# Moving conditioning-weight pieces off one gate chunk per layer, and splitting the relative-position preparation of the first block's FFN into two stages

A Trainium2 kernel in raw Bass, reviewed for correctness before it was run.

## The reference

~~~python
import math
import jax, jax.numpy as jnp
from jax import lax
import numpy as np
import jax
import jax.numpy as jnp
D_MODEL = 1024
BATCH = 1
SEQ = 256
DEPTH = 2
HEAD_DIM = 64
D_ATTN = D_MODEL // 2
ATTN_HEADS = D_ATTN // HEAD_DIM
Q_BLOCK = 128
D_CONV = D_MODEL // 4
CONV_K = 3
D_POOL = D_MODEL // 4
POOL_WINDOWS = (2, 4, 8, 16)
POOL_GROUPS = len(POOL_WINDOWS)
POOL_GROUP_DIM = D_POOL // POOL_GROUPS
POOL_OUT_DIM = D_MODEL // POOL_GROUPS
N_BRANCHES = 3
D_FF = -(-8 * D_MODEL // (3 * 256)) * 256
EPS = 1e-6
IN_SIZES = (D_ATTN, D_ATTN, D_ATTN, ATTN_HEADS, D_CONV, D_CONV, D_CONV, D_POOL, N_BRANCHES * D_MODEL)
D_IN = sum(IN_SIZES)
IN_SPLITS = tuple(int(v) for v in np.cumsum(IN_SIZES)[:-1])
def rmsnorm(x, g):
    xf = x.astype(jnp.float32)
    y = xf * lax.rsqrt(jnp.mean(xf * xf, axis=-1, keepdims=True) + EPS)
    return (y * g.astype(jnp.float32)).astype(x.dtype)
def forgetting_attention(q, k, v, logf):
    S = q.shape[2]
    c = jnp.cumsum(logf, axis=-1)
    scale = HEAD_DIM ** -0.5
    outs = []
    for i in range(S // Q_BLOCK):
        q0, q1 = i * Q_BLOCK, (i + 1) * Q_BLOCK
        qb = q[:, :, q0:q1]
        kb = k[:, :, :q1]
        vb = v[:, :, :q1]
        logits = jnp.einsum('bhqd,bhkd->bhqk', qb, kb, preferred_element_type=jnp.float32) * scale
        logits = logits + (c[:, :, q0:q1, None] - c[:, :, None, :q1])
        causal = (q0 + jnp.arange(Q_BLOCK))[:, None] >= jnp.arange(q1)[None, :]
        logits = jnp.where(causal, logits, -jnp.inf)
        p = jax.nn.softmax(logits, axis=-1)
        outs.append(jnp.einsum('bhqk,bhkd->bhqd', p.astype(vb.dtype), vb))
    return jnp.concatenate(outs, axis=2)
def short_conv_mixer(u, b_gate, c_gate, w):
    S = u.shape[1]
    z = c_gate * u
    zp = jnp.pad(z, ((0, 0), (CONV_K - 1, 0), (0, 0)))
    conv = w[0] * zp[:, 0:S]
    for j in range(1, CONV_K):
        conv = conv + w[j] * zp[:, j:j + S]
    return b_gate * conv
def pooling_mixer(u, w_grp, scale):
    Bsz, S, _ = u.shape
    uf = u.astype(jnp.float32)
    cs = jnp.cumsum(uf, axis=1)
    t = jnp.arange(S, dtype=jnp.float32)
    groups = []
    for g, w in enumerate(POOL_WINDOWS):
        sl = slice(g * POOL_GROUP_DIM, (g + 1) * POOL_GROUP_DIM)
        csg = cs[:, :, sl]
        lagged = jnp.pad(csg[:, :S - w], ((0, 0), (w, 0), (0, 0)))
        counts = jnp.minimum(t + 1.0, float(w))[None, :, None]
        groups.append((csg - lagged) / counts - uf[:, :, sl])
    d = jnp.stack(groups, axis=2).astype(u.dtype)
    out = jnp.einsum('bsgc,gcd->bsgd', d, w_grp).reshape(Bsz, S, D_MODEL)
    return out * scale
def first_inputs(seed: int = 0) -> dict:
    key = jax.random.key(seed)
    ks = jax.random.split(key, 16)
    nrm = lambda k, shape, fan_in: jax.random.normal(k, shape, jnp.float32) * (fan_in ** -0.5)
    return {
        "x": jax.random.normal(ks[0], (BATCH, SEQ, D_MODEL), jnp.float32),
        "norm_mix_g": 1.0 + 0.02 * jax.random.normal(ks[1], (DEPTH, D_MODEL), jnp.float32),
        "w_in": nrm(ks[2], (DEPTH, D_MODEL, D_IN), D_MODEL),
        "forget_b": jax.random.uniform(ks[3], (DEPTH, ATTN_HEADS), jnp.float32, 2.0, 5.0),
        "q_norm_g": 1.0 + 0.02 * jax.random.normal(ks[4], (DEPTH, HEAD_DIM), jnp.float32),
        "k_norm_g": 1.0 + 0.02 * jax.random.normal(ks[5], (DEPTH, HEAD_DIM), jnp.float32),
        "w_attn_out": nrm(ks[6], (DEPTH, D_ATTN, D_MODEL), D_ATTN),
        "conv_w": nrm(ks[7], (DEPTH, CONV_K, D_CONV), CONV_K),
        "w_conv_out": nrm(ks[8], (DEPTH, D_CONV, D_MODEL), D_CONV),
        "pool_w": nrm(ks[9], (DEPTH, POOL_GROUPS, POOL_GROUP_DIM, POOL_OUT_DIM), POOL_GROUP_DIM),
        "pool_scale": 1.0 + 0.1 * jax.random.normal(ks[10], (DEPTH, D_MODEL), jnp.float32),
        "w_o": nrm(ks[11], (DEPTH, D_MODEL, D_MODEL), D_MODEL),
        "norm_ffn_g": 1.0 + 0.02 * jax.random.normal(ks[12], (DEPTH, D_MODEL), jnp.float32),
        "w_ffn_in": nrm(ks[13], (DEPTH, D_MODEL, 2 * D_FF), D_MODEL),
        "w_ffn_out": nrm(ks[14], (DEPTH, D_FF, D_MODEL), D_FF),
    }
def first_block(x, norm_mix_g, w_in, forget_b, q_norm_g, k_norm_g, w_attn_out, conv_w,
              w_conv_out, pool_w, pool_scale, w_o, norm_ffn_g, w_ffn_in, w_ffn_out):
    Bsz, S, _ = x.shape
    def heads(t):
        return t.reshape(Bsz, S, ATTN_HEADS, HEAD_DIM).transpose(0, 2, 1, 3)
    for l in range(DEPTH):
        h = rmsnorm(x, norm_mix_g[l])
        proj = h @ w_in[l]
        q, k, v, f_logit, cx, cb, cc, px, gate_logit = jnp.split(proj, IN_SPLITS, axis=-1)
        qh = rmsnorm(heads(q), q_norm_g[l])
        kh = rmsnorm(heads(k), k_norm_g[l])
        vh = heads(v)
        logf = jax.nn.log_sigmoid((f_logit + forget_b[l]).astype(jnp.float32)).transpose(0, 2, 1)
        a = forgetting_attention(qh, kh, vh, logf).transpose(0, 2, 1, 3).reshape(Bsz, S, D_ATTN)
        y_attn = a @ w_attn_out[l]
        y_conv = short_conv_mixer(cx, cb, cc, conv_w[l]) @ w_conv_out[l]
        y_pool = pooling_mixer(px, pool_w[l], pool_scale[l])
        g = jax.nn.sigmoid(gate_logit).reshape(Bsz, S, N_BRANCHES, D_MODEL)
        merged = g[:, :, 0] * y_attn + g[:, :, 1] * y_conv + g[:, :, 2] * y_pool
        x = x + merged @ w_o[l]
        h = rmsnorm(x, norm_ffn_g[l])
        gt, up = jnp.split(h @ w_ffn_in[l], 2, axis=-1)
        x = x + (jax.nn.silu(gt) * up) @ w_ffn_out[l]
    return x
N_MIXERS = 2
N_MLA_LAYERS = (DEPTH + 1) // 2
N_DIL_LAYERS = DEPTH // 2
MLA_HEADS = 16
MLA_NOPE = 64
MLA_ROPE = 32
MLA_QK = MLA_NOPE + MLA_ROPE
MLA_V = 64
Q_LORA = 3 * D_MODEL // 8
KV_LORA = D_MODEL // 4
MLA_IN = Q_LORA + KV_LORA + MLA_ROPE
ROPE_THETA = 10000.0
DIL_GROUPS = ((128, 1), (512, 4), (2048, 16))
N_DIL_GROUPS = len(DIL_GROUPS)
DIL_HEADS = 16
DIL_HEAD_DIM = 64
DIL_IN = N_DIL_GROUPS * 3 * DIL_HEADS * DIL_HEAD_DIM
N_BUCKETS = 32
MAX_DISTANCE = 1024
D_FF_2 = 4 * D_MODEL
N_MOD = 6
def rms_norm(x, g):
    xf = x.astype(jnp.float32)
    y = xf * lax.rsqrt(jnp.mean(xf * xf, axis=-1, keepdims=True) + EPS)
    return (y * g.astype(jnp.float32)).astype(x.dtype)
def rope(x, pos):
    half = x.shape[-1] // 2
    inv = 1.0 / (ROPE_THETA ** (jnp.arange(half, dtype=jnp.float32) / half))
    ang = pos.astype(jnp.float32)[..., None] * inv
    ang = ang.reshape(ang.shape[:2] + (1,) * (x.ndim - 3) + (half,))
    cos, sin = jnp.cos(ang), jnp.sin(ang)
    x1 = x[..., :half].astype(jnp.float32)
    x2 = x[..., half:].astype(jnp.float32)
    out = jnp.concatenate([x1 * cos - x2 * sin, x2 * cos + x1 * sin], axis=-1)
    return out.astype(x.dtype)
def t5_bucket(rel):
    nb = N_BUCKETS // 2
    max_exact = nb // 2
    ret = jnp.where(rel > 0, nb, 0)
    n = jnp.abs(rel)
    nf = jnp.maximum(n, 1).astype(jnp.float32)
    large = max_exact + (jnp.log(nf / max_exact) / math.log(MAX_DISTANCE / max_exact)
                         * (nb - max_exact)).astype(jnp.int32)
    large = jnp.minimum(large, nb - 1)
    return ret + jnp.where(n < max_exact, n, large)
def dense_attention(q, k, v, scale):
    B, S, H, Dk = q.shape
    nq = S // Q_BLOCK
    qb = jnp.moveaxis(q.reshape(B, nq, Q_BLOCK, H, Dk), 1, 0)
    def block(qi):
        s = jnp.einsum('bqhd,bkhd->bhqk', qi, k, preferred_element_type=jnp.float32) * scale
        p = jax.nn.softmax(s, axis=-1).astype(v.dtype)
        return jnp.einsum('bhqk,bkhd->bqhd', p, v)
    o = lax.map(block, qb)
    return jnp.moveaxis(o, 0, 1).reshape(B, S, H, v.shape[-1])
def mla_mixer(h, pos, w_in, g_qa, w_qb, g_kva, w_kvb, g_q, g_k, w_o):
    B, S, _ = h.shape
    proj = h @ w_in
    q_lat = proj[..., :Q_LORA]
    kv_lat = proj[..., Q_LORA:Q_LORA + KV_LORA]
    k_rope = rope(proj[..., Q_LORA + KV_LORA:], pos)
    q = (rms_norm(q_lat, g_qa) @ w_qb).reshape(B, S, MLA_HEADS, MLA_QK)
    kv = (rms_norm(kv_lat, g_kva) @ w_kvb).reshape(B, S, MLA_HEADS, MLA_NOPE + MLA_V)
    q = jnp.concatenate([q[..., :MLA_NOPE], rope(q[..., MLA_NOPE:], pos)], axis=-1)
    k = jnp.concatenate([kv[..., :MLA_NOPE],
                         jnp.broadcast_to(k_rope[:, :, None, :], (B, S, MLA_HEADS, MLA_ROPE))],
                        axis=-1)
    v = kv[..., MLA_NOPE:]
    q = rms_norm(q, g_q)
    k = rms_norm(k, g_k)
    o = dense_attention(q, k, v, MLA_QK ** -0.5)
    return o.reshape(B, S, MLA_HEADS * MLA_V) @ w_o
def _to_residues(t, dilation):
    B, S = t.shape[:2]
    L = S // dilation
    t = t.reshape((B, L, dilation) + t.shape[2:])
    t = jnp.moveaxis(t, 2, 1)
    return t.reshape((B * dilation, L) + t.shape[3:])
def _from_residues(t, batch, dilation):
    L = t.shape[1]
    t = t.reshape((batch, dilation, L) + t.shape[2:])
    t = jnp.moveaxis(t, 1, 2)
    return t.reshape((batch, L * dilation) + t.shape[3:])
def dilated_group(q, k, v, pos, bias_table, window, dilation):
    B, S, H, Dh = q.shape
    half = window // (2 * dilation)
    blk = half
    L = S // dilation
    nb = -(-L // blk)
    Lp = nb * blk
    padq = Lp - L
    N = B * dilation
    qr, kr, vr, pr = (_to_residues(t, dilation) for t in (q, k, v, pos))
    qb = jnp.pad(qr, ((0, 0), (0, padq), (0, 0), (0, 0))).reshape(N, nb, blk, H, Dh)
    def key_blocks(t):
        pad = [(0, 0), (blk, padq + blk)] + [(0, 0)] * (t.ndim - 2)
        t = jnp.pad(t, pad).reshape((N, nb + 2, blk) + t.shape[2:])
        return jnp.concatenate([t[:, :-2], t[:, 1:-1], t[:, 2:]], axis=2)
    kb, vb, pk = key_blocks(kr), key_blocks(vr), key_blocks(pr)
    pq = jnp.pad(pr, ((0, 0), (0, padq))).reshape(N, nb, blk)
    qi = jnp.arange(nb)[:, None] * blk + jnp.arange(blk)[None, :]
    ki = jnp.arange(nb)[:, None] * blk - blk + jnp.arange(3 * blk)[None, :]
    valid = ((ki[:, None, :] >= 0) & (ki[:, None, :] < L)
             & (jnp.abs(qi[:, :, None] - ki[:, None, :]) <= half))
    bucket = t5_bucket(pk[:, :, None, :] - pq[:, :, :, None])
    bias = jnp.moveaxis(bias_table[bucket], -1, 2).astype(jnp.float32)
    s = jnp.einsum('nbqhd,nbkhd->nbhqk', qb, kb,
                   preferred_element_type=jnp.float32) * (DIL_HEAD_DIM ** -0.5) + bias
    s = jnp.where(valid[None, :, None], s, -jnp.inf)
    lse = jax.nn.logsumexp(s, axis=-1)
    p = jnp.exp(s - lse[..., None]).astype(v.dtype)
    o = jnp.einsum('nbhqk,nbkhd->nbqhd', p, vb).reshape(N, Lp, H, Dh)[:, :L]
    lse = jnp.moveaxis(lse, 2, 3).reshape(N, Lp, H)[:, :L]
    return _from_residues(o, B, dilation), _from_residues(lse, B, dilation)
def dilated_mixer(h, pos, w_in, g_q, g_k, rel_bias, w_o):
    B, S, _ = h.shape
    proj = (h @ w_in).reshape(B, S, N_DIL_GROUPS, 3, DIL_HEADS, DIL_HEAD_DIM)
    outs, lses = [], []
    for gi, (window, dilation) in enumerate(DIL_GROUPS):
        q = rms_norm(proj[:, :, gi, 0], g_q[gi])
        k = rms_norm(proj[:, :, gi, 1], g_k[gi])
        v = proj[:, :, gi, 2]
        table = rel_bias[:, gi * DIL_HEADS:(gi + 1) * DIL_HEADS]
        o, lse = dilated_group(q, k, v, pos, table, window, dilation)
        outs.append(o)
        lses.append(lse)
    o_all = jnp.stack(outs, axis=0)
    wts = jax.nn.softmax(jnp.stack(lses, axis=0), axis=0)
    o = jnp.einsum('gbsh,gbshd->bshd', wts.astype(o_all.dtype), o_all)
    return o.reshape(B, S, DIL_HEADS * DIL_HEAD_DIM) @ w_o
def second_inputs(seed: int = 0) -> dict:
    key = jax.random.key(seed)
    ks = jax.random.split(key, 24)
    f32 = jnp.float32
    nrm = lambda k, shape, s: jax.random.normal(k, shape, f32) * s
    gain = lambda k, shape: 1.0 + 0.05 * jax.random.normal(k, shape, f32)
    D = D_MODEL
    return {
        "x": nrm(ks[0], (BATCH, SEQ, D), 1.0),
        "c": nrm(ks[1], (BATCH, D), 1.0),
        "positions": jnp.broadcast_to(jnp.arange(SEQ, dtype=jnp.int32), (BATCH, SEQ)),
        "ada_w": nrm(ks[2], (DEPTH, D, N_MOD * D), 0.5 * D ** -0.5),
        "ada_b": nrm(ks[3], (DEPTH, N_MOD * D), 0.02),
        "norm_mix": gain(ks[4], (DEPTH, D)),
        "norm_mlp": gain(ks[5], (DEPTH, D)),
        "mlp_w1": nrm(ks[6], (DEPTH, D, D_FF_2), D ** -0.5),
        "mlp_w2": nrm(ks[7], (DEPTH, D_FF_2, D), D_FF_2 ** -0.5),
        "mla_w_in": nrm(ks[8], (N_MLA_LAYERS, D, MLA_IN), D ** -0.5),
        "mla_g_qa": gain(ks[9], (N_MLA_LAYERS, Q_LORA)),
        "mla_w_qb": nrm(ks[10], (N_MLA_LAYERS, Q_LORA, MLA_HEADS * MLA_QK), Q_LORA ** -0.5),
        "mla_g_kva": gain(ks[11], (N_MLA_LAYERS, KV_LORA)),
        "mla_w_kvb": nrm(ks[12], (N_MLA_LAYERS, KV_LORA, MLA_HEADS * (MLA_NOPE + MLA_V)), KV_LORA ** -0.5),
        "mla_g_q": gain(ks[13], (N_MLA_LAYERS, MLA_QK)),
        "mla_g_k": gain(ks[14], (N_MLA_LAYERS, MLA_QK)),
        "mla_w_o": nrm(ks[15], (N_MLA_LAYERS, MLA_HEADS * MLA_V, D), (MLA_HEADS * MLA_V) ** -0.5),
        "dil_w_in": nrm(ks[16], (N_DIL_LAYERS, D, DIL_IN), D ** -0.5),
        "dil_g_q": gain(ks[17], (N_DIL_LAYERS, N_DIL_GROUPS, DIL_HEAD_DIM)),
        "dil_g_k": gain(ks[18], (N_DIL_LAYERS, N_DIL_GROUPS, DIL_HEAD_DIM)),
        "dil_w_o": nrm(ks[19], (N_DIL_LAYERS, DIL_HEADS * DIL_HEAD_DIM, D), (DIL_HEADS * DIL_HEAD_DIM) ** -0.5),
        "rel_bias": nrm(ks[20], (N_BUCKETS, N_DIL_GROUPS * DIL_HEADS), 0.3),
    }
def second_block(x, c, positions, ada_w, ada_b, norm_mix, norm_mlp, mlp_w1, mlp_w2,
              mla_w_in, mla_g_qa, mla_w_qb, mla_g_kva, mla_w_kvb, mla_g_q, mla_g_k, mla_w_o,
              dil_w_in, dil_g_q, dil_g_k, dil_w_o, rel_bias):
    B, S, D = x.shape
    cond = jax.nn.silu(c)
    for i in range(DEPTH):
        mod = (cond @ ada_w[i] + ada_b[i]).reshape(B, N_MOD, D)
        shift1, scale1, gate1 = mod[:, 0, None, :], mod[:, 1, None, :], mod[:, 2, None, :]
        shift2, scale2, gate2 = mod[:, 3, None, :], mod[:, 4, None, :], mod[:, 5, None, :]
        h = rms_norm(x, norm_mix[i]) * (1 + scale1) + shift1
        j = i // N_MIXERS
        if i % N_MIXERS == 0:
            y = mla_mixer(h, positions, mla_w_in[j], mla_g_qa[j], mla_w_qb[j], mla_g_kva[j],
                          mla_w_kvb[j], mla_g_q[j], mla_g_k[j], mla_w_o[j])
        else:
            y = dilated_mixer(h, positions, dil_w_in[j], dil_g_q[j], dil_g_k[j], rel_bias, dil_w_o[j])
        x = x + gate1 * y
        h = rms_norm(x, norm_mlp[i]) * (1 + scale2) + shift2
        x = x + gate2 * (jnp.square(jax.nn.relu(h @ mlp_w1[i])) @ mlp_w2[i])
    return x
def setup_inputs(seed=0):
    out = dict(first_inputs(seed))
    for name, value in second_inputs(seed + 1).items():
        if name != "x":
            out[name + "_2"] = value
    return out
def reference(
    x, norm_mix_g, w_in, forget_b, q_norm_g, k_norm_g, w_attn_out, conv_w, w_conv_out, pool_w,
    pool_scale, w_o, norm_ffn_g, w_ffn_in, w_ffn_out, c_2, positions_2, ada_w_2, ada_b_2,
    norm_mix_2, norm_mlp_2, mlp_w1_2, mlp_w2_2, mla_w_in_2, mla_g_qa_2, mla_w_qb_2, mla_g_kva_2,
    mla_w_kvb_2, mla_g_q_2, mla_g_k_2, mla_w_o_2, dil_w_in_2, dil_g_q_2, dil_g_k_2, dil_w_o_2,
    rel_bias_2,
):
    x = first_block(
        x, norm_mix_g, w_in, forget_b, q_norm_g, k_norm_g, w_attn_out, conv_w, w_conv_out,
        pool_w, pool_scale, w_o, norm_ffn_g, w_ffn_in, w_ffn_out,
    )
    return second_block(
        x, c_2, positions_2, ada_w_2, ada_b_2, norm_mix_2, norm_mlp_2, mlp_w1_2, mlp_w2_2,
        mla_w_in_2, mla_g_qa_2, mla_w_qb_2, mla_g_kva_2, mla_w_kvb_2, mla_g_q_2, mla_g_k_2,
        mla_w_o_2, dil_w_in_2, dil_g_q_2, dil_g_k_2, dil_w_o_2, rel_bias_2,
    )
_drawn_inputs = setup_inputs
def setup_inputs(seed=0):
    import zlib
    import numpy as np
    out = dict(_drawn_inputs(seed))
    spreads = {}
    factors = {'q_norm_g': 8.0,
     'k_norm_g': 8.0,
     'norm_ffn_g': 3.127,
     'norm_mix_2': 8.0,
     'norm_mlp_2': 2.954,
     'mla_g_qa_2': 8.0,
     'mla_w_qb_2': 3.361,
     'mla_g_kva_2': 8.0,
     'mla_g_q_2': 8.0,
     'mla_g_k_2': 8.0,
     'dil_g_q_2': 8.0,
     'dil_g_k_2': 8.0,
     'rel_bias_2': 8.0}
    for name, (base, spread) in spreads.items():
        noise = np.random.default_rng([zlib.crc32(name.encode()), seed]).standard_normal(out[name].shape)
        drawn = base * np.exp(spread * noise) if base else spread * noise
        out[name] = jnp.asarray(drawn.astype(out[name].dtype))
    for name, factor in factors.items():
        out[name] = (out[name] * factor).astype(out[name].dtype)
    return out
~~~

## The kernel before

This version passed the check below.

Parts that the change does not touch are left out, as marked.

~~~python
from contextlib import ExitStack
import concourse.bass as bass
from concourse import mybir
F32 = mybir.dt.float32
F32R = mybir.dt.float32r
BF16 = mybir.dt.bfloat16
I32 = mybir.dt.int32
ALU = mybir.AluOpType
ACT = mybir.ActivationFunctionType
AX = mybir.AxisListType.X
P = 128
S = 256
TT = S // P
D = 1024
DK = D // P
DEPTH = 2
EPS = 1e-6
H1, HD = 8, 64
DA = H1 * HD
DC = D // 4
FF1 = 2816
NF1 = FF1 // 256
FF2 = 4 * D
NF2 = FF2 // 256
MH, MQK, MNOPE, MROPE = 16, 96, 64, 32
QL, KVL = 384, 256
HG = 4
DH = 16
NG = 3
HB = 4
F_AT = 3 * DA
CX_AT = F_AT + H1
CB_AT, CC_AT, PX_AT, G_AT = CX_AT + DC, CX_AT + 2 * DC, CX_AT + 3 * DC, CX_AT + 4 * DC
POOL_WINDOWS = (2, 4, 8, 16)
PAD = 16
DIL = ((128, 1), (512, 4), (2048, 16))
NEG = -1e30
RAW = 3
SPL = 3
WB, AB = 3, 5
AR = 3
NP_ADA = 24
NU = S // 8
NR = 102
BW = 4 * P
_FAR = [15, 27, 50, 91, 166, 305, 559]
# ... lines 47 to 54 left out
def host_constants():
# ... lines 56 to 71 left out
    c["freq"] = np.tile((1.0 / (10000.0 ** (np.arange(half, dtype=np.float32) / half))).astype(np.float32), (P, 1))
# ... lines 73 to 83 left out
def block_pair(nc, ins, out):
    A = ins
    with ExitStack() as ctx:
        def sem(name):
            return ctx.enter_context(nc.semaphore(name))
        def sb(name, shape, dt=F32, at=None):
            return (at or ctx).enter_context(nc.sbuf_tensor(name, shape, dt))
        bias_dram = nc.dram_tensor("head_bias", (TT, P, DH, BW), F32, kind="Internal").ap()
        sums_dram = nc.dram_tensor("forget_sums", (DEPTH, H1, S), F32, kind="Internal").ap()
# ... lines 93 to 105 left out
        NA_ROWS, NB_ROWS = 97, 108
# ... lines 107 to 125 left out
        C_QA, C_KVA = 92, 95
# ... lines 127 to 208 left out
        bank = [ctx.enter_context(nc.psum_tensor(f"bank{i}", [P, 512], F32)) for i in range(WB + AB)]
# ... lines 210 to 220 left out
        s_first, s_second = sem("first_block_low_ready"), sem("second_block_ready")
        s_half = [sem(n) for n in ("first_chunk_half_arrived", "first_half_high_ready", "first_half_low_ready")]
        s_hhi, s_hlo, s_xn2 = sem("h_high_ready"), sem("h_low_ready"), sem("x_upper_half_normed")
        s_sq = sem("head_squares_ready")
        s_z, s_zt, s_cum = sem("forget_logit_ready"), sem("forget_softplus_ready"), sem("forget_sum_ready")
        s_cv, s_cvhi, s_cvlo = sem("conv_ready"), sem("conv_high_ready"), sem("conv_low_ready")
        s_pd = sem("pool_ready")
        s_nmax, s_exp, s_rz = sem("row_max_ready"), sem("exp_ready"), sem("row_sum_inverted")
        s_athi = sem("attn_high_ready")
        s_hidhi, s_hidlo = sem("hidden_high_ready"), sem("hidden_low_ready")
        s_ada = [sem(f"ada_arrived{i}") for i in range(AR)]
        s_adaused, s_csil, s_cload = sem("ada_piece_used"), sem("cond_ready"), sem("cond_loaded")
        s_bin, s_g = sem("bias_inputs_loaded"), sem("steps_built")
        s_bout, s_bld = sem("bias_stored"), [sem(f"bias_loaded{i}") for i in range(4)]
        s_bst, s_pn = sem("bias_staged"), sem("probabilities_normed")
        s_pn1, s_pnm = sem("forgetting_probabilities_normed"), sem("latent_probabilities_normed")
        s_mods, s_kn, s_kev = sem("mods_ready"), sem("keys_normed"), sem("keys_evacuated")
        s_sqq, s_sqk = sem("query_squares_ready"), sem("key_squares_ready")
        s_poolw, s_freq = sem("pool_weights_loaded"), sem("frequencies_loaded")
        s_final, s_latss, s_hn = sem("result_ready"), sem("latent_squares_summed"), sem("head_squares_summed")
        s_roped, s_krope, s_hid32 = sem("queries_rotated"), sem("shared_keys_rotated"), sem("hidden_ready")
        s_sumq, s_sumk = sem("query_squares_summed"), sem("key_squares_summed")
        s_x2, s_mg, s_scaled = sem("x_updated"), sem("branches_merged"), sem("weights_gated")
        s_ypused = sem("pool_branch_gated")
        s_dc, s_ac, s_pc = sem("vector_step"), sem("scalar_step"), sem("pool_step")
        s_out = sem("out_stored")
        chunks, chunk_at, names = [], {}, []
        def chunk(name, src):
            chunk_at[name] = len(chunks)
            names.append(name)
            chunks.append(src)
        DIL_ORDER = ((0, 0), (0, 1), (1, 0), (1, 1), (2, 0), (2, 1), (0, 2), (1, 2), (2, 2))
        BRANCH_ORDER = (8, 9, 10, 11, 4, 5, 6, 7, None, 0, 1, 2, 3)
        def kmajor(w, c0, n):
            return w[:, c0:c0 + n].rearrange("(k p) n -> p k n", p=P)
        for l in range(DEPTH):
            w_in = A["w_in"][l]
            for n, c0 in (("Q", 0), ("K", DA), ("V", 2 * DA)):
                for c in range(2):
                    chunk((n, l, c), kmajor(w_in, c0 + 256 * c, 256))
            for n, c0 in (("PX", PX_AT), ("CX", CX_AT), ("CC", CC_AT), ("CB", CB_AT)):
                chunk((n, l), kmajor(w_in, c0, 256))
            for c in BRANCH_ORDER:
                if c is None:
                    chunk(("CO", l), kmajor(A["w_conv_out"][l], 0, D))
                else:
                    chunk(("G", l, c), kmajor(w_in, G_AT + 256 * c, 256))
            for c in range(2):
                chunk(("AO", l, c), kmajor(A["w_attn_out"][l], 512 * c, 512))
            for c in range(4):
                chunk(("WO", l, c), kmajor(A["w_o"][l], 256 * c, 256))
            for c in range(NF1 + 1):
                if c < NF1:
                    chunk(("GT", l, c), kmajor(A["w_ffn_in"][l], 256 * c, 256))
                    chunk(("UP", l, c), kmajor(A["w_ffn_in"][l], FF1 + 256 * c, 256))
                if c:
                    chunk(("DN", l, c - 1), kmajor(A["w_ffn_out"][l][256 * (c - 1):256 * c, :], 0, D))
        for i in range(DEPTH):
            if i == 0:
                for c in range(3):
                    chunk(("LI", c), kmajor(A["mla_w_in_2"][0], 256 * c, min(256, 672 - 256 * c)))
                for n, c in (("QB", 0), ("KV", 0), ("QB", 1), ("QB", 2), ("KV", 1), ("QB", 3)):
                    if n == "QB":
                        chunk((n, c), kmajor(A["mla_w_qb_2"][0], 384 * c, 384))
                    else:
                        chunk((n, c), kmajor(A["mla_w_kvb_2"][0], D * c, D))
                for c in range(4):
                    chunk(("MO", 0, c), kmajor(A["mla_w_o_2"][0], 256 * c, 256))
            else:
                for j in range(4):
                    for g, n in DIL_ORDER:
                        chunk(("D", j, g, n), kmajor(A["dil_w_in_2"][0], (3 * g + n) * D + 256 * j, 256))
                for c in range(4):
                    chunk(("MO", 1, c), kmajor(A["dil_w_o_2"][0][256 * c:256 * c + 256, :], 0, D))
            for c in range(NF2 + 1):
                if c < NF2:
                    chunk(("M1", i, c), kmajor(A["mlp_w1_2"][i], 256 * c, 256))
                if c:
                    chunk(("M2", i, c - 1), kmajor(A["mlp_w2_2"][i][256 * (c - 1):256 * c, :], 0, D))
        NEAR_NORM = (("M1", 0, 0), ("M1", 0, 1), ("D", 0, 0, 0), ("D", 0, 0, 1), ("D", 0, 1, 0))
        ada_after = {}
        for c, name in enumerate(names):
            behind_norm = name[0] == "GT" and name[2] == 0 or name in NEAR_NORM
            wanted = name[0] in ("PX", "CX", "CC", "CB", "G", "CO", "GT", "D") or name[:2] == ("M1", 0) \
                or name[0] == "UP" and name[2] in (5, 8)
            wanted = wanted and not behind_norm
            if wanted and len(ada_after) < 4 * NP_ADA:
                ada_after[c] = len(ada_after)
        assert len(ada_after) == 4 * NP_ADA
        def view(buf, c):
            kk, n = chunks[c].shape[1:]
            return buf[:, 0:kk * n].rearrange("p (k n) -> p k n", k=kk)
        h_done, n_pairs = {}, 0
        for name, k in ((("nrm", 0), 4), (("mg", 0), 4), (("nrm", 1), 4), (("nrm", 2), 4), (("mg", 1), 4),
                        (("nrm", 3), 4), (("nrm", 4), 4), (("lat",), 3), (("nrm", 5), 4), (("nrm", 6), 4),
                        (("nrm", 7), 4)):
            n_pairs += k
            h_done[name] = n_pairs
        X2 = {("MO", 0): 0, ("M2", 0): 3, ("MO", 1): 7}
        RSTD_OF = (0, 6, 8, 14, 16, 28, 30, 56)
        TURN_EARLY = {e: (0, 1, 2, 3, 4, 5, 6, 7) if e == 0 else (0, 1, 3, 4, 5, 6, 7) if e in (1, 3) else
                      (3, 4, 5, 6, 7) if e == 5 else (0, 3, 4, 5) if e == 7 else (0, 1, 2, 3, 4, 5) for e in range(8)}
        def low_done(e, kp):
            return h_done[("nrm", e)] - DK // 2 + kp + 1
        COLS, BIN, BOUT = 16 * 3, 16 * 7, 16 * 2
        jobs, chunk_done = {}, {}
        def strided(ap):
            return ap.rearrange("p (c b a) -> p a b c", a=4, b=4)
        def classed(ap):
            return ap.rearrange("p (a b c) -> p a b c", a=4, b=4)
        def unit_keys(l, u):
            return P * (1 - l if u < NU // 2 else l) + 8 * (u % (NU // 2))
        def blocks(t):
            return (0, 1 - t), (0, t), (1, t), (2, t)
        def unit1(l, h): return 8 * l + h
        def unitm(h): return 16 + h
        def unitd(h): return 32 + h
        def full(eng, name):
            s, n, b, _ = jobs[name]
            eng.wait_ge(s, n)
            return bank[b]
        def drain_sem(name):
            return drained[jobs[name][2]]
        def emptied(eng, name):
            _, _, b, k = jobs[name]
            eng.wait_ge(drained[b], k)
        def idle(*_):
            pass
        def forgetting_heads(scores, gate, conv_out, norm_probs, turn_probs, pool_branches, values):
            left = list(BRANCH_ORDER)
            def fill():
                c = left.pop(0)
                if c is None:
                    conv_out()
                else:
                    gate(c)
            scores(0, left[0])
            fill()
            fill()
            for p in range(H1 // 2):
                norm_probs(p)
                fill()
                turn_probs(p)
                if p < H1 // 2 - 1:
                    scores(p + 1, left[0])
                if p in (1, 2):
                    pool_branches(p - 1)
                fill()
                values(p)
            while left:
                fill()
        LAST = DH // HB - 1
        LAST_VALUES = ("D", LAST, NG - 1, 2)
        def dilated(project, scores, norm_probs, turn_probs, values, project_out):
            left = [("D", j, g, m3) for j in range(DH // HB) for g, m3 in DIL_ORDER]
            def ahead(n=1):
                for _ in range(n):
                    project(left.pop(0))
            ahead(3 * NG - 1)
            for j in range(LAST):
                for p in range(HB // 2):
                    scores(j, p, left[0])
                    ahead()
                    norm_probs(j, p)
                    ahead()
                    turn_probs(j, p)
                    ahead()
                    values(j, p)
                    ahead(1 + p)
            scores(LAST, 0, left[0])
            norm_probs(LAST, 0)
# ... lines 392 to 401 left out
        GM = MH // HG
        SPLIT_AT = {0: 4, 3: 5, 6: 6}
        def latent_heads(queries, keys, turn_queries, turn_keys, begin_head, end_head, after_head):
            for i in range(MH + 4):
                g, r = divmod(i, HG)
                begin_head(i)
                if r == 0 and g + 1 < GM:
                    turn_queries(g + 1)
                if r == 1 and g + 2 < GM:
                    queries(g + 2)
                if r == 2 and g + 1 < GM:
                    turn_keys(g + 1)
                if r == 3 and g + 2 < GM:
                    keys(g + 2)
                end_head(i)
# ... lines 417 to 419 left out
        def _(pe):
# ... lines 421 to 456 left out
            def await_pair(what, t, k):
                if not what or t:
                    return
                if what[0] == "nrm" and k == 0:
                    pe.wait_ge(s_first, what[1] + 1)
                elif k % 2 == 0 or (what[0] == "nrm" and k == 1):
                    pe.wait_ge(s_hlo, h_done[what] - DK // 2 + k // 2 + 1)
            def block_order(parts, kk, first_of):
# ... lines 465 to 470 left out
            def feature_major(name, w, cols, a_hi, a_lo, k0, kk, first_of=None, between=idle):
                bk = begin("w", name)
                for t, k, start, stop in block_order(len(cols), kk, first_of):
                    if t and k == 0:
                        between()
                    await_pair(first_of, t, k)
# ... lines 477 to 480 left out
            def token_major(name, w, c0, nc_, a_hi, a_lo, k0, kk, toks=(0, 1), first_of=None, between=idle,
                            kind="w"):
                bk = begin(kind, name)
                for i, k, start, stop in block_order(len(toks), kk, first_of):
                    if i and k == 0:
                        between()
                    await_pair(first_of, i, k)
                    if name == ("Q", 0, 0) and (i, k) == (0, DK // 2):
                        pe.wait_ge(s_lo, 1)
                    t = toks[i]
# ... lines 491 to 500 left out
            def norm(e, xn):
                banks = {}
                def turn_block(k, t):
                    if k not in banks:
                        banks[k] = begin("wwwaaaaa"[k], ("nrm", e, k), freed_by=(s_hlo, low_done(e, k // 2)))
                    return pe.transpose(banks[k][:, P * t:P * t + P], xn[:, t, P * k:P * k + P], ident[:, :])
# ... lines 507 to 511 left out
                for k in range(DK):
                    if k in (0, DK // 2):
                        pe.wait_ge((s_xn, s_xn2)[k // (DK // 2)], 2 * e + 2)
                    if k not in banks:
                        turn_block(k, 0)
                    end(turn_block(k, 1), ("nrm", e, k))
# ... lines 518 to 521 left out
            def ffn_down(key, c, accs, nf, hid0, halfway=idle):
# ... lines 523 to 525 left out
                for t in range(TT):
                    if t:
                        halfway()
                    for half in range(2):
                        for k in range(2):
                            m = mm3(accs[2 * t + half][:, :], aT_hi[:, sl + k, P * t:P * t + P],
                                    aT_lo[:, sl + k, P * t:P * t + P], w[0][:, k, 512 * half:512 * half + 512],
                                    w[1][:, k, 512 * half:512 * half + 512], c == 0 and k == 0, c == nf - 1 and k == 1)
                        if c == nf - 1 or (t, half) == (1, 1):
                            n["acc"] += 1
# ... lines 536 to 540 left out
            for l in range(DEPTH):
# ... lines 542 to 632 left out
                def biases(*units):
                    for u in units:
                        if not 0 <= u < NU:
                            continue
                        pe.wait_ge(s_g, NU * l + u + 1)
# ... lines 638 to 752 left out
            def end_head(i):
                if 2 <= i < MH + 2:
# ... lines 755 to 761 left out
                    end(m, ("T", u))
                if i >= 4 and i % 2 == 0:
                    pair = unitm(i - 4) // 2
                    for h in range(2):
# ... lines 766 to 843 left out
            def out_step(step):
# ... lines 845 to 849 left out
                if q == 0:
                    if c not in out_weights:
                        out_weights[c] = weights(("MO", 1, c))
                    for k in ks:
                        emptied(pe, ("OT", unitd(2 * (2 * c + k)) // 2))
                w = out_weights[c]
                for k in ks:
                    m = mm3(accs[q][:, :], aT_hi[:, 2 * c + k, P * t:P * t + P], aT_lo[:, 2 * c + k, P * t:P * t + P],
                            w[0][:, k, 512 * half:512 * half + 512], w[1][:, k, 512 * half:512 * half + 512],
                            (c, k) == (0, 0), (c, k) == (3, 1))
                if (c < 3 and q == 3) or step >= 16:
                    n["acc"] += 1
                    m.then_inc(s_acc, 1)
# ... lines 863 to 873 left out
        def _(sp):
            for t in range(TT):
                sp.dma_start(x[:, t, :], A["x"][0, P * t:P * t + P, :]).then_inc(s_x[t], 16)
            for c, src in enumerate(chunks):
# ... lines 878 to 896 left out
                if name[0] == "PX":
# ... lines 898 to 900 left out
                    sp.dma_start(poolw[:, :, :], A["pool_w"][l].rearrange("(a b) c d -> (b c) a d", b=2))\
                      .then_inc(s_poolw, 16)
                if name[0] == "UP" and name[2] == 0:
                    l = name[1]
                    sp.wait_ge(s_xn, 2 * (2 * l + 1) + 2)
                    for dst, a in ((posb[:, :], A["positions_2"][0:1, :].broadcast_to([96, S])), (thr[:, :], A["thr"]),
# ... lines 907 to 909 left out
                        sp.dma_start(dst, a).then_inc(s_bin, 16)
                if name[0] == "GT" and name[2] == 7:
                    l = name[1]
                    sp.wait_ge(s_bst, NU * l + NU // 2)
                    sp.dma_start(bias_dram[l][:, :, 0:P], far[:, :, :]).then_inc(s_bout, 16)
                if name[0] == "DN" and name[2] == NF1 - 1:
                    l = name[1]
                    sp.wait_ge(s_bst, NU * l + NU)
# ... lines 918 to 1000 left out
        def _(act):
# ... lines 1002 to 1108 left out
            for l in range(DEPTH):
# ... lines 1110 to 1210 left out
                def stage_biases(*units):
                    for u in units:
                        if not 0 <= u < NU:
                            continue
                        nm = ("B", l, u)
# ... lines 1216 to 1357 left out
            def end_head(i):
                if 2 <= i < MH + 2:
                    u = unitm(i - 2)
                    bt = full(act, ("T", u))
                    act.activation(PTm[u % 4][:, :, :], bt[:, :].rearrange("p (a s) -> p a s", a=2), ACT.Copy)\
                       .then_inc(drain_sem(("T", u)), 1)
                if i >= 4 and i % 2 == 0:
                    at_high(unitm(i - 4) // 2, (i - 4) // 2)
            def after_head(i):
# ... lines 1367 to 1389 left out
            def project(chunk_name):
                _, j, g, m3 = chunk_name
                split_ahead(chunk_name)
                if m3 < 2:
                    r = 8 + 6 * j + 2 * g + m3
                    head_squares(chunk_name, r, sqh2[r % 2])
                    if j == 0 and g:
                        bias_load(2 * g - 2 + m3)
                else:
# ... lines 1399 to 1429 left out
        def _(dve):
# ... lines 1431 to 1435 left out
            def split_ahead(name, ahead=2):
                while split_next[0] <= min(chunk_at[name] + ahead, len(chunks) - 1):
# ... lines 1438 to 1440 left out
                    dve.tensor_tensor(view(wlo[c % SPL], c), view(raw[c % RAW], c), view(whi[c % SPL], c).bitcast(F32),
                                      ALU.subtract).then_inc(s_lo, 1)
                    if c + 1 < len(chunks) and names[c + 1][:2] == ("MO", 1):
                        gate_weights(c + 1)
                    if c in ada_after:
# ... lines 1446 to 1567 left out
            def finish_head_norm():
                if not unfinished:
                    return
                i, job, r, buf = unfinished.pop(0)
# ... lines 1572 to 1618 left out
            for l in range(DEPTH):
# ... lines 1620 to 1677 left out
                        u = unit1(l, 2 * p + h)
                        bk = full(dve, ("S", u))
                        dve.wait_ge(s_lbias, u + 1)
                        if p:
                            dve.wait_ge(s_exp, 2 * (u - 2) + 2)
                        for t, (a, b) in enumerate(segs):
                            ins = dve.tensor_tensor_reduce(L1[h][:, a:b], bk[:, a:b], lbias[:, 2 * p + h, a:b], 1.0, NEG,
                                                           ALU.add, ALU.max, mx[:, h, t:t + 1])
                            if t == 0:
                                link(ins)
                        ins.then_inc(drain_sem(("S", u)), 1)
                        emptied(dve, ("S", u))
                        dve.tensor_scalar(nmax[:, h, :], mx[:, h, :], -1.0, None, ALU.mult).then_inc(s_nmax, 1)
                def norm_probs(p):
                    for h in range(2):
                        u = unit1(l, 2 * p + h)
                        dve.wait_ge(s_exp, 2 * u + 2)
                        if u >= 2:
                            dve.wait_ge(s_pn1, u - 1)
                        dve.reciprocal(rz[:, h, :], zsum[:, h, :]).then_inc(s_rz, 1)
                        dve.wait_ge(s_rz, u + 1)
                        for t, (a, b) in enumerate(segs):
                            ins = dve.tensor_scalar(P1[h][:, a:b], P1[h][:, a:b], rz[:, h, t:t + 1], None, ALU.mult)
                        ins.then_inc(s_pn1, 1)
                def gated(what, br, jp):
                    nm = (what, l, jp)
                    bk = full(dve, nm)
                    gt = gates[:, DK * br + 2 * jp:DK * br + 2 * jp + 2, :]
                    dve.scalar_tensor_tensor(out=mt[jp % 2][:, :, :], in0=gt, scalar=1.0,
                                             in1=bk[:, :].rearrange("p (a s) -> p a s", a=2), op0=ALU.add,
                                             op1=ALU.mult).then_inc(drain_sem(nm), 1)
                    emptied(dve, nm)
                    m2 = mg[:, 2 * jp:2 * jp + 2, :]
                    return dve.tensor_tensor(m2, m2, mt[jp % 2][:, :, :], ALU.add)
                def conv_out():
                    emptied(dve, ("G", l, 7))
                    emptied(dve, ("G", l, 6))
                    emptied(dve, ("G", l, 5))
                    dve.wait_ge(s_ypused, 4 * l + 4)
                    for jp in range(4):
                        link(gated("YC", 1, jp))
                    split_ahead(("CO", l))
                def pool_branches(gp):
                    for gi in (2 * gp, 2 * gp + 1):
                        emptied(dve, ("YP", l, gi))
                        emptied(dve, ("G", l, 8 + gi))
                        m2 = mg[:, 2 * gi:2 * gi + 2, :]
                        dve.scalar_tensor_tensor(out=m2, in0=m2, scalar=1.0, in1=mt[gi % 2][:, :, :], op0=ALU.add,
                                                 op1=ALU.mult).then_inc(s_ypused, 1)
                forgetting_heads(scores, lambda c: split_ahead(("G", l, c)), conv_out, norm_probs, idle, pool_branches,
                                 lambda p: at_low(unit1(l, 2 * p) // 2, p))
                for c in range(1, 4):
                    emptied(dve, ("G", l, c))
                split_ahead(("AO", l, 0))
                for jp in range(4):
                    gated("YA", 0, jp).then_inc(s_mg, 1)
                    h_low(mg[:, 2 * jp:2 * jp + 2, :], hT_lo[:, 2 * jp:2 * jp + 2, :], hT_hi[:, 2 * jp:2 * jp + 2, :], 0.5)
                split_ahead(("AO", l, 1))
                for c in range(4):
                    nm = ("WO", l, c)
                    if c == 3:
                        break
                    split_ahead(nm)
                    bk = full(dve, nm)
                    xs = x[:, :, 256 * c:256 * c + 256]
                    dve.tensor_tensor(xs, xs, bk[:, :].rearrange("p (t n) -> p t n", t=TT), ALU.add).then_inc(drain_sem(nm), 1)
                for t in range(TT):
                    nm = ("WO", l, 3, t)
                    bk = full(dve, nm)
                    xs = x[:, t, 768:]
                    dve.tensor_tensor(xs, xs, bk[:, 0:256], ALU.add).then_inc(drain_sem(nm), 1)
                    if t == 0:
                        norm_mean(2 * l + 1, 0)
                norm(2 * l + 1, xnf)
                norm_out(2 * l + 1, lambda k: colA[:, c_ffn(l) + k:c_ffn(l) + k + 1])
                def prepare_steps():
                    dve.wait_ge(s_bin, BIN * (l + 1))
                    link(dve.tensor_single_scalar(ihi[:, :], posb[:, :], 16, ALU.arith_shift_right))
                    link(dve.tensor_single_scalar(ilo[:, :], posb[:, :], 65535, ALU.bitwise_and))
                    link(dve.tensor_copy(hi16[:, :], ihi[:, :]))
                    link(dve.tensor_copy(lo16[:, :], ilo[:, :]))
                    link(dve.tensor_scalar(relhi[:, :], hi16[:, :], hi16[:, 0:1], 65536.0, ALU.subtract, ALU.mult))
                    link(dve.tensor_scalar(rello[:, :], lo16[:, :], lo16[:, 0:1], None, ALU.subtract))
                    link(dve.tensor_tensor(classed(relk[0:96, :]), strided(relhi[:, :]), strided(rello[:, :]), ALU.add))
                    link(dve.tensor_scalar(relq[0:96, :], relk[0:96, :], thr[:, 0:1], None, ALU.add))
                    emptied(dve, ("steps", l))
                    link(dve.tensor_copy(dsel[96:NR, :], negsel[96:NR, :]))
                    for n in range(3):
                        link(dve.tensor_copy(dpart[:, n, :], dres[:, n, :]))
                        if n < 2:
                            link(dve.tensor_tensor(dres[:, n + 1, :], dres[:, n, :], dpart[:, n, :], ALU.subtract))
                        link(dve.tensor_copy(dsel[32 * n:32 * n + 32, :], dpart[32 * n:32 * n + 32, n, :]))
                def steps_of(*units):
                    for u in units:
                        if not 0 <= u < NU:
                            continue
                        if u >= 4:
                            full(dve, ("B", l, u - 4))
                        k0 = unit_keys(l, u)
                        dve.tensor_tensor(Gst[u % 4][:, :, :],
                                          relk[:, k0:k0 + 8].unsqueeze(2).broadcast_to([NR, 8, P]),
                                          relq[:, P * l:P * l + P].unsqueeze(1).broadcast_to([NR, 8, P]), ALU.is_ge)\
                           .then_inc(s_g, 1)
                for c in range(NF1 + 1):
                    u0 = 4 * (c - 2)
                    if c < NF1:
                        split_ahead(("GT", l, c))
                        steps_of(u0 + 2)
                        split_ahead(("UP", l, c))
                        steps_of(u0 + 3)
                        emptied(dve, ("GT", l, c))
                        nm = ("UP", l, c)
                        bk = full(dve, nm)
                        dve.tensor_tensor(h32[c % 2][:, :, :], bk[:, :].rearrange("p (a s) -> p a s", a=2), sg[c % 2][:, :, :],
                                          ALU.mult).then_inc(drain_sem(nm), 1)
                        emptied(dve, nm)
                        dve.wait_ge(s_hidhi, NF1 * l + c + 1)
                        sl = 2 * (c % 3)
                        dve.tensor_tensor(aT_lo[:, sl:sl + 2, :], h32[c % 2][:, :, :], aT_hi[:, sl:sl + 2, :].bitcast(F32),
                                          ALU.subtract).then_inc(s_hidlo, 1)
                    if c:
                        split_ahead(("DN", l, c - 1), 2 if c < NF1 else 1)
                    else:
                        bk = full(dve, ("steps", l))
                        dve.tensor_copy(dres[:, 0, :], bk[0:96, 0:NG * DH]).then_inc(drain_sem(("steps", l)), 1)
                    if c == 1:
                        prepare_steps()
                    if c < NF1:
                        steps_of(u0 + 4, u0 + 5)
                for q in range(4):
                    nm = ("DN", l, "sum", q)
                    t, half = divmod(q, 2)
                    bk = full(dve, nm)
                    xs = x[:, t, 512 * half:512 * half + 512]
                    dve.tensor_tensor(xs, xs, bk[:, :], ALU.add).then_inc(drain_sem(nm), 1)
                    if q == 2:
                        norm_mean(2 * l + 2, 0)
                dve.wait_ge(s_bout, BOUT * (l + 1))
            def norm2(ev, i, which, xn, order=classed):
                norm(ev, xn)
                norm2_out(ev, i, which, order)
            def wo():
                emptied(dve, ("gb", 0, 1))
                emptied(dve, ("gb", 0, 0))
                for c in range(4):
                    nm = ("MO", 0, c)
                    y = gy0[c % 2]
                    rows = gbc0
                    if c == 3:
                        break
                    split_ahead(nm)
                    bk = full(dve, nm)
                    dve.tensor_tensor(y[:, :, :], bk[:, :].rearrange("p (t n) -> p t n", t=TT),
                                      rows[:, 256 * c:256 * c + 256].unsqueeze(1).broadcast_to([P, TT, 256]), ALU.mult)\
                       .then_inc(drain_sem(nm), 1)
                    emptied(dve, nm)
                    xs = x[:, :, 256 * c:256 * c + 256]
                    ins = dve.tensor_tensor(xs, xs, y[:, :, :], ALU.add)
                    if c < 2:
                        link(ins)
                    else:
                        ins.then_inc(s_x2, 1)
                for t in range(TT):
                    nm = ("MO", 0, 3, t)
                    bk = full(dve, nm)
                    dve.tensor_tensor(y[:, t, :], bk[:, 0:256], rows[:, 768:], ALU.mult).then_inc(drain_sem(nm), 1)
                    emptied(dve, nm)
                    xs = x[:, t, 768:]
                    dve.tensor_tensor(xs, xs, y[:, t, :], ALU.add).then_inc(s_x2, 1)
                    if t == 0:
                        norm_mean(5, 0)
            def add_out():
                for q in range(4):
                    nm = ("MO", 1, "sum", q)
                    t, half = divmod(q, 2)
                    bk = full(dve, nm)
                    xs = x[:, t, 512 * half:512 * half + 512]
                    dve.tensor_tensor(xs, xs, bk[:, :], ALU.add).then_inc(drain_sem(nm), 1)
                    emptied(dve, nm)
                    dve.sem_inc(s_x2, 1)
                norm_mean(7, 0)
            def mlp(i):
                norm2(5 + 2 * i, i, 1, xnp)
                for c in range(NF2 + 1):
                    if c < NF2:
                        nm = ("M1", i, c)
                        split_ahead(nm)
                        emptied(dve, nm)
                        dve.tensor_tensor(h32[c % 2][:, :, :], rl[c % 2][:, :, :], rl[c % 2][:, :, :], ALU.mult)\
                           .then_inc(s_hid32, 1)
                        dve.wait_ge(s_hidhi, 2 * NF1 + NF2 * i + c + 1)
                        sl = 2 * (c % 3)
                        dve.tensor_tensor(aT_lo[:, sl:sl + 2, :], h32[c % 2][:, :, :], aT_hi[:, sl:sl + 2, :].bitcast(F32),
                                          ALU.subtract).then_inc(s_hidlo, 1)
                    if c:
                        split_ahead(("M2", i, c - 1), 2 if c < NF2 else 1)
                emptied(dve, ("gb", 2 * i + 1, 1))
                for q in range(4):
                    nm = ("M2", i, "sum", q)
                    t, half = divmod(q, 2)
                    bk = full(dve, nm)
                    dve.tensor_tensor(gy2[:, :], bk[:, :], gbc2[:, 512 * half:512 * half + 512], ALU.mult)\
                       .then_inc(drain_sem(nm), 1)
                    emptied(dve, nm)
                    xs = x[:, t, 512 * half:512 * half + 512]
                    ins = dve.tensor_tensor(xs, xs, gy2[:, :], ALU.add)
                    if i == DEPTH - 1:
                        ins.then_inc(s_final, 1)
                        dve.wait_ge(s_final, q + 1)
                    else:
                        ins.then_inc(s_x2, 1)
                        dve.wait_ge(s_x2, X2[("M2", 0)] + q + 1)
# ... lines 1890 to 1997 left out
            def end_head(i):
                if i >= 5 and i % 2:
                    at_low(unitm(i - 5) // 2, (i - 5) // 2)
            def after_head(i):
                g, r = divmod(i, HG)
                if r == 2 and g + 2 < GM:
                    query_sums(g + 2)
                if r == 0 and 2 <= g + 1 < GM:
                    key_sums(g + 1)
                if r == 1 and 2 <= g + 1 < GM:
                    norm_keys(g + 1)
                if i - 1 in SPLIT_AT:
# ... lines 2010 to 2076 left out
NAMES = ["x", "norm_mix_g", "w_in", "forget_b", "q_norm_g", "k_norm_g", "w_attn_out", "conv_w", "w_conv_out", "pool_w",
# ... lines 2078 to 2096 left out
def kernel(**inputs):
# ... lines 2098 to 2103 left out
    for name, a in list(given.items()) + list(host_constants().items()) + list(host_columns(given).items()):
# ... lines 2105 to 2108 left out
        aps[name] = nc.dram_tensor(f"in_{name}", a.shape, mybir.dt.from_np(a.dtype), kind="ExternalInput").ap()
    out = nc.dram_tensor("out_0", (1, S, D), F32, kind="ExternalOutput").ap()
# ... lines 2111 to 2114 left out
~~~

## The change

The change relieves the vector engine at two busy places. One gate chunk per layer in the attention phase, the fourth in `BRANCH_ORDER`, no longer carries a piece of the conditioning (ada) weights, so the later pieces move to later chunks of the `wanted` list. The position arithmetic that produces `relk` and `relq` now runs in FFN trip 0, straight after the `steps` bank is evacuated. Only the three-way split of the table, now `prepare_table`, stays in trip 1 before the first step unit.

~~~diff
--- before.py
+++ after.py
@@ -302,9 +302,9 @@
         for c, name in enumerate(names):
             behind_norm = name[0] == "GT" and name[2] == 0 or name in NEAR_NORM
             wanted = name[0] in ("PX", "CX", "CC", "CB", "G", "CO", "GT", "D") or name[:2] == ("M1", 0) \
                 or name[0] == "UP" and name[2] in (5, 8)
-            wanted = wanted and not behind_norm
+            wanted = wanted and not behind_norm and not (name[0] == "G" and name[2] == BRANCH_ORDER[3])
             if wanted and len(ada_after) < 4 * NP_ADA:
                 ada_after[c] = len(ada_after)
         assert len(ada_after) == 4 * NP_ADA
         def view(buf, c):
@@ -1759,8 +1759,9 @@
                     link(dve.tensor_scalar(relhi[:, :], hi16[:, :], hi16[:, 0:1], 65536.0, ALU.subtract, ALU.mult))
                     link(dve.tensor_scalar(rello[:, :], lo16[:, :], lo16[:, 0:1], None, ALU.subtract))
                     link(dve.tensor_tensor(classed(relk[0:96, :]), strided(relhi[:, :]), strided(rello[:, :]), ALU.add))
                     link(dve.tensor_scalar(relq[0:96, :], relk[0:96, :], thr[:, 0:1], None, ALU.add))
+                def prepare_table():
                     emptied(dve, ("steps", l))
                     link(dve.tensor_copy(dsel[96:NR, :], negsel[96:NR, :]))
                     for n in range(3):
                         link(dve.tensor_copy(dpart[:, n, :], dres[:, n, :]))
@@ -1799,10 +1800,11 @@
                         split_ahead(("DN", l, c - 1), 2 if c < NF1 else 1)
                     else:
                         bk = full(dve, ("steps", l))
                         dve.tensor_copy(dres[:, 0, :], bk[0:96, 0:NG * DH]).then_inc(drain_sem(("steps", l)), 1)
+                        prepare_steps()
                     if c == 1:
-                        prepare_steps()
+                        prepare_table()
                     if c < NF1:
                         steps_of(u0 + 4, u0 + 5)
                 for q in range(4):
                     nm = ("DN", l, "sum", q)
~~~

## The check

The check is the build for the chip, then a run in the instruction-level simulator with its race detector on. The run must end, and the outputs must be finite and agree with the reference within bounds. The ways it can end:

A. it passes
B. a data race: two accesses to the same memory (SBUF, PSUM or DRAM) that nothing orders, a PSUM bank conflict among them
C. a semaphore race: a wait that different increments can meet, or an increment or clear that is not ordered with a wait and can change what the wait sees
D. deadlock or hang: instructions wait on each other for ever, whether the build finds the cycle, the simulator stops, or the run times out
E. NaN or inf turns up in an output or on the way
F. wrong values: finite, but they differ from the reference by more than the check allows
G. a read of memory that was never written or still holds another tile's data, or an access out of bounds
H. the build refuses the kernel: no space, an operand or instruction that the hardware rules do not allow, or a check of the builder such as low-precision accumulation
I. the chip stops the program with an error

## The review, before the run

**Second hunk: position preparation.**
- **Producer before consumer.** `prepare_steps` now runs at c = 0 and `prepare_table` at c = 1. The first real unit comes from `steps_of(u0 + 4, u0 + 5)` at c = 1, where u0 = -4 gives units 0 and 1. At c = 0 the units are -4 and -3 and are skipped. `relk`, `relq` and `dsel` are therefore complete before the first `s_g` increment.
- **Dependence on `steps`.** The moved part never reads `dres`. `emptied(dve, ("steps", l))` travels with the code that does.
- **Wait on `s_bin`.** SP issues the seven loads at chunk ("UP", l, 0), behind a wait on `s_xn`. DVE has already consumed that chunk at c = 0, so no cycle forms.
- **Reuse at l = 1.** `relk` and `relq` are read only on DVE, by the `is_ge` of layer 0 and, for `relk`, by the `tensor_scalar` that forms `relq`, earlier in the same queue. Each DVE write goes through `link`.
- **Aliasing of the scratch.** The allocations are not shown. By the end of trip 0, DVE has waited on GT 0, UP 0, `s_hidhi` and the steps bank, so PE and ACT are past the norm. The remaining risk is small.

**First hunk: piece placement.** `ada_after` numbers the pieces in chunk order, and 24 consecutive pieces (`NP_ADA`) form one modulation group. There are four groups, for norms 4, 5, 6 and 7.

Count before the change:
- Each first-block layer has PX, CX, CC, CB (4), G (12), CO (1), GT without c = 0 (10) and UP 5 and 8 (2). That is 29, or 58 for two layers.
- M1 of layer 0 gives 16 - 2 = 14, so 72 pieces are placed when its last chunk has passed.
- 72 = 3 × 24, so group 2 closes exactly at the end of M1 0.
- Group 3 takes 24 of the 33 eligible D chunks.

Count after the change:
- Each layer has 28, so 56, plus 14 makes 70.
- D still offers 33, so 103 candidates cover 96 and `assert len(ada_after) == 4 * NP_ADA` holds. The assert checks the total, not the group deadlines.
- Pieces 70 and 71, the last two of group 2, now ride on ("D", 0, 1, 1) and ("D", 0, 2, 0), because `NEAR_NORM` excludes the first three D chunks.
- Groups 0, 1 and 3 still close in time.

**Is that too late?** Group 2 holds shift, scale and gate of the second layer's mixer.
- Its norm, event 6, precedes every D projection. The last split in `mlp(0)` is `split_ahead(("M2", i, c - 1), ... 1)`, which reaches only ("D", 0, 0, 0).
- DVE handles a piece inside `split_ahead`. ("D", 0, 1, 1) is split when ("D", 0, 0, 1) is projected, after norm 6.
- With `SPL = 3`, splitting ("D", 0, 1, 1) into `wlo[c % SPL]` needs PE to have finished ("D", 0, 0, 0). PE cannot run that chunk without the normalised `hT` of event 6.
- If event 6 waits for the whole group through `s_mods` or a count of 72, the cycle is closed. The norm waits for piece 71, piece 71 for D splits, those splits for PE, and PE for the norm.

**The escape.** If pieces run shift, scale, gate and the waits are per part, the two late pieces belong to the gate. If that is needed only by `gate_weights` for ("MO", 1), the kernel would pass. These waits are in the omitted lines.

Against this, UP 5 and 8 add exactly four pieces. They replace the four lost to GT 0 (twice) and M1 0 0 and 0 1, restoring 72. Without them 101 candidates would still satisfy the assert, so the likely reason for them is the deadline at 72.

**Other classes.** Ring use (`AR = 3`) is keyed by piece number and shifts consistently. Shapes, dtypes and arithmetic are unchanged. An unguarded read of unfinished modulations would be a data race or a read of unwritten data, but `s_mods` exists to guard it.

The least trusted place is the new `wanted` line, through group 2's deadline at norm 6.

Chances: A 0.18, B 0.04, C 0.02, D 0.68, E 0.02, F 0.02, G 0.02, H 0.02, I 0.00.

Forecast: D

## The result

The version deadlocked.

~~~text
DeadlockException: Deadlock detected!
simulate(): machine quiescent with 20 timeline(s) still parked — deadlock:
  core 0 I-13443: parked on SemWait { wait: SyncWait { sync_type: semaphore, id: 104, ant_name: Some("low_part_ready"), wait_mode: sem_ge_imm, wait_value: Some(170), wait_reg: None }, receive_overhead_ns: 0 }
  core 0 I-13806: parked on SemWait { wait: SyncWait { sync_type: semaphore, id: 132, ant_name: Some("mean_square_ready"), wait_mode: sem_ge_imm, wait_value: Some(31), wait_reg: None }, receive_overhead_ns: 35 }
  core 0 I-13808: parked on DeviceAcquire { device: Engine { engine: Pool, component: WAIT_STAGE }, role: OTHER, parts: DeviceParts { mask: 65535, mode: 0 } }
  core 0 I-13810: parked on DeviceAcquire { device: Engine { engine: Pool, component: WAIT_STAGE }, role: OTHER, parts: DeviceParts { mask: 65535, mode: 0 } }
  core 0 I-13812: parked on DeviceAcquire { device: Engine { engine: Pool, component: WAIT_STAGE }, role: OTHER, parts: DeviceParts { mask: 65535, mode: 0 } }
  core 0 I-13814: parked on DeviceAcquire { device: Engine { engine: Pool, component: WAIT_STAGE }, role: OTHER, parts: DeviceParts { mask: 65535, mode: 0 } }
  core 0 I-13816: parked on DeviceAcquire { device: Engine { engine: Pool, component: WAIT_STAGE }, role: OTHER, parts: DeviceParts { mask: 65535, mode: 0 } }
  core 0 I-13818: parked on DeviceAcquire { device: Engine { engine: Pool, component: WAIT_STAGE }, role: OTHER, parts: DeviceParts { mask: 65535, mode: 0 } }
  core 0 I-13820: parked on DeviceAcquire { device: Engine { engine: Pool, component: WAIT_STAGE }, role: OTHER, parts: DeviceParts { mask: 65535, mode: 0 } }
  core 0 I-13822: parked on DeviceAcquire { device: Engine { engine: Pool, component: WAIT_STAGE }, role: OTHER, parts: DeviceParts { mask: 65535, mode: 0 } }
  core 0 I-13830: parked on DeviceAcquire { device: Engine { engine: Pool, component: ISSUE_QUEUE }, role: OTHER, parts: DeviceParts { mask: 65535, mode: 0 } }
  core 0 I-15601: parked on SemWait { wait: SyncWait { sync_type: semaphore, id: 105, ant_name: Some("projection_summed"), wait_mode: sem_ge_imm, wait_value: Some(266), wait_reg: None }, receive_overhead_ns: 8 }
  core 0 I-15603: parked on DeviceAcquire { device: Engine { engine: Activation, component: WAIT_STAGE }, role: OTHER, parts: DeviceParts { mask: 65535, mode: 0 } }
  core 0 I-15605: parked on DeviceAcquire { device: Engine { engine: Activation, component: WAIT_STAGE }, role: OTHER, parts: DeviceParts { mask: 65535, mode: 0 } }
  core 0 I-1843
~~~

## The repair

A later version passed the same check. Against the failing version:

~~~diff
--- before.py
+++ after.py
@@ -296,19 +296,19 @@
                 if c < NF2:
                     chunk(("M1", i, c), kmajor(A["mlp_w1_2"][i], 256 * c, 256))
                 if c:
                     chunk(("M2", i, c - 1), kmajor(A["mlp_w2_2"][i][256 * (c - 1):256 * c, :], 0, D))
         NEAR_NORM = (("M1", 0, 0), ("M1", 0, 1), ("D", 0, 0, 0), ("D", 0, 0, 1), ("D", 0, 1, 0))
         ada_after = {}
         for c, name in enumerate(names):
             behind_norm = name[0] == "GT" and name[2] == 0 or name in NEAR_NORM
             wanted = name[0] in ("PX", "CX", "CC", "CB", "G", "CO", "GT", "D") or name[:2] == ("M1", 0) \
-                or name[0] == "UP" and name[2] in (5, 8)
+                or name[0] == "UP" and name[2] in (5, 7, 9)
             wanted = wanted and not behind_norm and not (name[0] == "G" and name[2] == BRANCH_ORDER[3])
             if wanted and len(ada_after) < 4 * NP_ADA:
                 ada_after[c] = len(ada_after)
         assert len(ada_after) == 4 * NP_ADA
         def view(buf, c):
             kk, n = chunks[c].shape[1:]
             return buf[:, 0:kk * n].rearrange("p (k n) -> p k n", k=kk)
         h_done, n_pairs = {}, 0
         for name, k in ((("nrm", 0), 4), (("mg", 0), 4), (("nrm", 1), 4), (("nrm", 2), 4), (("mg", 1), 4),
~~~

## Why

The fault is the added term `and not (name[0] == "G" and name[2] == BRANCH_ORDER[3])`. It removes one carrier chunk per layer and puts none back before a deadline that nothing checks.

**The count.** `ada_after` numbers the pieces in chunk order, and four groups of `NP_ADA = 24` make up `4 * NP_ADA`. Before the change each first-block layer carried 4 + 12 + 1 + 10 + 2 = 29 pieces. Two layers and the 14 eligible `("M1", 0, c)` chunks made 58 + 14 = 72, so the third group ended exactly on `("M1", 0, 15)`. After the change the sum is 56 + 14 = 70. `NEAR_NORM` excludes the first three D chunks, so piece 70 goes to `("D", 0, 1, 1)` and piece 71 to `("D", 0, 2, 0)`. The assert still holds, because the remaining pieces all find later D chunks.

**Where the machine stopped.**
- Each first-block layer has 62 chunks, the latent mixer 13 and the first `mlp` 32. D therefore starts at chunk 169, and `("D", 0, 1, 1)` is chunk 172.
- The low-part subtract ends with `.then_inc(s_lo, 1)` once per chunk. Reading `low_part_ready` as `s_lo`, the wait for 170 means that the low part of chunk 169, `("D", 0, 0, 0)`, was never counted.
- On DVE that split is reached in `mlp(0)`, in the trip with c = 15, through `split_ahead(("M2", i, c - 1), 2 if c < NF2 else 1)`: M2 14 is chunk 167, and 167 + 2 = 169.
- The wait for `mean_square_ready` of 31 equals `RSTD_OF[6] + 1`. It reads as the first mean of norm 6, which comes after that loop. The instructions parked behind it are on Pool.

**The cycle.** In chunk order 169 comes first, and pieces 70 and 71 ride three and four chunks later. With `RAW = 3` and `SPL = 3`, chunk 172 reuses the buffers of chunk 169, so it cannot pass before 169 is finished. If a step that 169 depends on waits for the whole third group, that step waits for piece 70, which waits for chunk 172, which waits for chunk 169.

A wait for `s_lo` of 170 fits PE before it uses chunk 169. It also fits SP before it refills the raw buffer for chunk 172, the carrier of piece 70. The message does not name the engine of that instruction.

**The repair.** `name[2] in (5, 7, 9)` in place of `(5, 8)` gives each layer one more UP carrier. The sum is again 2 × 29 + 14 = 72, and the third group again ends on `("M1", 0, 15)`. This restores the deadline by scheduling and is a cure, not a silenced check. It does not add a check for the deadline.

The split of `prepare_steps` and `prepare_table` has nothing to do with the fault, since the passing version keeps it. The passing version also keeps the G exclusion, so that exclusion did harm here for want of a replacement before the deadline.

**Not settled.** The code that waits for the third group is left out. What `projection_summed` 266 stands for, and where PE and DVE stood, cannot be read from the truncated list. The middle edges of the cycle are inferred from the counts and from the repair.

## On a chip

Yes: the waits depend on each other through ordinary semaphores, so the kernel would hang on a chip until the execute times out. This rests on the cycle inferred from the code and on the Trainium skill's page "Debugging Trainium Hangs", which gives an unsatisfiable set of semaphore waits as a usual cause; no chip run is shown.

## The review in hindsight

The review was right, and the deciding step was the count against the group boundary: "Count after the change", 56 + 14 = 70, set beside 72 = 3 × 24. Noticing that "The assert checks the total, not the group deadlines" kept the surviving assert from settling the matter. Asking why UP 5 and 8 were in the list at all also pointed at the deadline.

The exact place where the cycle closes was drawn too late. The review let `mlp(0)` finish the split of `("D", 0, 0, 0)`, then blocked on `("D", 0, 1, 1)` because "PE cannot run that chunk without the normalised `hT` of event 6". The tool shows a wait for a low-part count of 170 unmet, so chunk 169 itself was not finished, and the mean of norm 6 never arrived. The stall therefore lies before norm 6's mean.

The review rightly said that the last split call in `mlp(0)`, with ahead 1, reaches no further than chunk 169. It did not note that M2 14 with ahead 2 already gives 167 + 2 = 169, one trip earlier. The misplaced stall does not change the cause.

## What to carry to other kernels

When work pieces are assigned to carrier slots by counting through a list, recount after any slot is removed, and compare each group's last piece with the point where that group is first needed. An assert on the total does not protect the intermediate deadlines: here 96 pieces still found carriers while two of the third group slipped past theirs. When a carrier is dropped to relieve one busy place, add another before the same deadline, as the repair did. In a deadlock message, turn the awaited counts back into chunk and event numbers, since they show how far the machine really came.
